# A change to a kernel

A Trainium2 kernel in raw Bass. Each change is traced through the code before it is run; then its result is given, and at the end why.

## The inputs

From the reference program:

~~~python
D_MODEL = 1024
BATCH = 1
SEQ = 2048
DEPTH = 1
D_MIX = D_MODEL
NORM_EPS = 1e-6
GLA_HEADS = 4
GLA_DK = 64
GLA_DV = 128
GLA_KW = GLA_HEADS * GLA_DK
GLA_VW = GLA_HEADS * GLA_DV
GLA_GATE_RANK = 16
GLA_TAU = 16.0
GLA_CHUNK = 64
RWKV_HEAD = 64
RWKV_W = D_MIX - GLA_VW
RWKV_HEADS = RWKV_W // RWKV_HEAD
RWKV_DECAY_RANK = 64
RWKV_A_RANK = 64
RWKV_GN_EPS = 64e-5
GLA_SPLITS = (GLA_KW, GLA_KW, GLA_VW, GLA_GATE_RANK, GLA_VW)
RWKV_SHIFT_SPLITS = (RWKV_W, RWKV_W, RWKV_W, RWKV_DECAY_RANK, RWKV_A_RANK)
GLA_IN = sum(GLA_SPLITS)
RWKV_SHIFT_W = sum(RWKV_SHIFT_SPLITS)
RWKV_IN = RWKV_SHIFT_W + RWKV_W
IN_WIDTH = GLA_IN + RWKV_IN
GRID_W = 64
CTX_LEN = 256
N_MIXERS = 3
MIX_SHORTCONV = 0
MIX_HYENA = 1
MIX_ATTN = 2
CONV_W = 3
EPS = 1e-6
HY_ORDER = 2
HY_EMB = 33
HY_BANDS = (HY_EMB - 1) // 2
HY_FILTER_HIDDEN = 64
HY_FAST_DECAY = 0.3
HY_SLOW_DECAY = 1.5
HY_TARGET = 1e-2
HEAD_DIM = 128
N_Q_HEADS = D_MODEL // HEAD_DIM
N_KV_HEADS = 2
AXIS_DIM = HEAD_DIM // 2
def setup_inputs(seed=0):
    out = dict(first_inputs(seed))
    for name, value in second_inputs(seed + 1).items():
        if name != "x":
            out[name + "_2"] = value
    return out
def setup_inputs(seed=0):
    import zlib
    import numpy as np
    out = dict(_drawn_inputs(seed))
    spreads = {}
    factors = {'gla_gate_bias': 3.004,
     'rwkv_w_up': 3.572,
     'rwkv_a0': 3.399,
     'rwkv_k_k': 2.676,
     'rwkv_ln_w': 2.889,
     'rwkv_ln_b': 6.505,
     'ada_b_2': 3.568,
     'norm_g_2': 4.091}
    for name, (base, spread) in spreads.items():
        noise = np.random.default_rng([zlib.crc32(name.encode()), seed]).standard_normal(out[name].shape)
        drawn = base * np.exp(spread * noise) if base else spread * noise
        out[name] = jnp.asarray(drawn.astype(out[name].dtype))
    for name, factor in factors.items():
        out[name] = (out[name] * factor).astype(out[name].dtype)
    return out
~~~

## The kernel

This version passes the check below. Parts that the changes do not touch are left out, as marked.

~~~python
from contextlib import ExitStack
import numpy as np
import concourse.bass as bass
from concourse import mybir
F32 = mybir.dt.float32
U32 = mybir.dt.uint32
ALU = mybir.AluOpType
ACT = mybir.ActivationFunctionType
AX = mybir.AxisListType
P = 128
T = 2048
D = 1024
KD = D // P
TT = T // P
EARLY = 4
Q = 4
QT = T // Q
# ... lines 18 to 25 left out
NE, CAP = 16, 256
# ... lines 27 to 43 left out
        s = signal if signal is not None else self.chain
        self.n[s.num] = self.n.get(s.num, 0) + 1
        instruction.then_inc(s, 1)
        self.engine.wait_ge(s, self.n[s.num])
def semaphores(nc, ctx, names):
    return {name: ctx.enter_context(nc.semaphore(f"{ctx.name}_{name}")) for name in names}
def meet(nc, s):
    numbers = [x.num for x in s.values()]
    nc.all_engine_barrier(sems_to_clear=range(min(numbers), max(numbers) + 1))
class Phase(ExitStack):
    def __init__(self, name):
        super().__init__()
# ... lines 56 to 61 stand in the diff
def rwkv(nc, k, x, norm_w_col, c_col, w_in, w_up, a_up, cols, mu_lora_col, mT):
    HP, NT, NG = 4, 16, 32
    F32R = mybir.dt.float32r
    BF16 = mybir.dt.bfloat16
    wv = w_in.rearrange("(kb p) n -> p kb n", p=P)
    with Phase("rw") as ctx:
        s = semaphores(nc, ctx, [
            "small", "ones", "silu", "derived", "x0", "x1", "x2", "x3", "xsq", "xvar", "xsd", "rstd", "scaled", "scaled_a", "x_turned", "h", "h_hi", "h_lo_p", "h_lo_v",
            "hs0", "hs1", "hs2", "hs3", "w0", "w1", "w_hi", "w_lo", "job",
            "lraw", "lmix", "lora", "tw", "sw", "ta", "cs", "pcs", "exps", "r_exp", "raw", "mixed", "kk", "kk_sq", "ssq",
            "k_forms", "r_form", "rk", "n2_part", "n2", "tg", "gate", "bonus", "pre",
            "chain_v",
            "tr", "tr_kept", "sc", "sc_half", "sc_kept", "nil", "nt0", "nt", "t_turned", "corner", "corner_kept", "t", "nil_across", "nt_raw", "t_raw", "e", "e_kept", "dt",
            "x", "x_kept", "wu", "wu_kept", "gh", "q_part", "gh_kept", "state_mm", "state", "y_in", "y_first", "y", "y_kept",
            "centred", "ysq", "yvar", "ysd", "ynorm", "out", "stored"])
# ... lines 77 to 80 left out
        wraw = [sb(nc, ctx, f"w_loaded{i}", [P, KD, P]) for i in range(NRAW)]
# ... lines 82 to 84 left out
        par = sb(nc, ctx, "head_params", [P, HP, 12])
# ... lines 86 to 92 left out
        raws = [sb(nc, ctx, f"raw{i}", [P, QT]) for i in range(2)]
# ... lines 94 to 123 left out
        x_in, hs_out = [s[f"x{i}"] for i in range(4)], [s[f"hs{i}"] for i in range(4)]
        w_raw_in = (s["w0"], s["w1"])
# ... lines 126 to 131 left out
        job, before = {}, []
# ... lines 133 to 159 left out
        with nc.Block() as block:
            @block.tensor
            def _(pe):
# ... lines 163 to 181 left out
                def product(i, name, parts):
# ... lines 183 to 187 left out
                    hi, lo = w_hi[n % 3], w_lo[n % 3]
                    for part in parts:
# ... lines 190 to 192 left out
                        for kb in range(4 * part, 4 * part + 4):
                            nc.tensor.matmul(psum, lo[:, kb, :], h_hi[:, kb, :], start=(kb == 0), stop=False)
                            nc.tensor.matmul(psum, hi[:, kb, :], h_lo[:, kb, :], start=False, stop=False)
                            mm = nc.tensor.matmul(psum, hi[:, kb, :], h_hi[:, kb, :], start=False, stop=(kb == KD - 1))
# ... lines 197 to 441 left out
            def _(sp):
                for t in range(4):
                    sp.dma_start(xt[:, t, :], x[0, t * P:(t + 1) * P, :]).then_inc(x_in[t], 16)
# ... lines 445 to 449 left out
                sp.dma_start(par[:], cols.rearrange("h p c -> p h c")).then_inc(s["small"], 16)
# ... lines 451 to 464 left out
                def load_x(q):
                    sp.wait_ge(s["h_lo_p"], 4 * q)
                    sp.wait_ge(s["h_lo_v"], 4 * q)
                    for n in range(4):
                        sp.wait_ge(hs_out[n], 32 * q)
                        sp.dma_start(xt[:, n, :], x[0, (4 * q + n) * P:(4 * q + n + 1) * P, :]).then_inc(x_in[n], 16)
                def store(i):
                    sp.wait_ge(s["out"], i + 1)
                    sp.dma_start(mT[i % HP + 4][:, i // HP * QT:(i // HP + 1) * QT], ob[:]).then_inc(s["stored"], 16)
# ... lines 474 to 478 left out
                for g in slots:
                    i, half = tile_of(g)
                    for part in range(5):
                        if half == 0 and part == 0 and 0 <= i - 4 < NT:
                            store(i - 4)
# ... lines 484 to 490 left out
                sp.wait_ge(s["stored"], 16 * NT)
# ... lines 492 to 494 left out
            def _(act):
# ... lines 496 to 503 left out
                def square_x(t):
                    act.wait_ge(x_in[t % 4], t // 4 * 16 + 16)
# ... lines 506 to 523 left out
                def keep_block(i, name):
# ... lines 525 to 527 left out
                    if name == "lr":
                        if q:
                            act.wait_ge(s["stored"], 16 * (i - 3))
# ... lines 531 to 537 left out
                    else:
                        m = ("k", "r", "v").index(name)
                        n, mu = 3 * i + m, par[:, i % HP, (1, 0, 2)[m]:(1, 0, 2)[m] + 1]
# ... lines 541 to 543 left out
                        nc.scalar.activation(carry[:, (q + 1) % 2, i % HP, m:m + 1], psum[:, QT - 1:QT], ACT.Copy, scale=mu).then_inc(s["raw"], 1)
# ... lines 545 to 570 left out
                def keys(i):
# ... lines 572 to 575 left out
                    nc.scalar.activation(kk[:], kx[:], ACT.Copy, scale=par[:, i % HP, 5:6]).then_inc(s["kk"], 1)
                    nc.scalar.activation(sq[:], kx[:], ACT.Square, scale=par[:, i % HP, 5:6]).then_inc(s["kk_sq"], 1)
# ... lines 578 to 683 left out
            def _(dve):
# ... lines 685 to 696 left out
                def keep_lo(x):
# ... lines 698 to 700 left out
                    at = (slice(None), slice(4 * b, 4 * b + 4), slice(n % 4 * P, n % 4 * P + P))
                    nc.vector.tensor_tensor(h_lo[at], staged(x), h_hi[at].bitcast(F32), ALU.subtract).then_inc(s["h_lo_v"], 1)
# ... lines 703 to 711 left out
                def mix_raw(i, name, dst):
# ... lines 713 to 715 left out
                    dve.wait_ge(s["raw"], n + 1)
# ... lines 717 to 738 left out
                def bonus_terms(i):
                    go.settle()
                    dve.wait_ge(s["ssq"], i + 1)
                    go.put(nc.vector.scalar_tensor_tensor(rk[:], r[:], par[:, i % HP, 7:8], a[:], ALU.mult, ALU.mult), s["rk"])
# ... lines 743 to 780 left out
                def keep_final(i):
                    go.settle()
                    dve.wait_ge(s["job"], job[("y", i)] + 1)
                    wait_for(dve, s["stored"], i * 16)
                    go.put(nc.vector.scalar_tensor_tensor(ob[:], psum_of(("y", i)), par[:, i % HP, 8:9], bonus[i % 3][:], ALU.mult, ALU.add), s["pre"])
                def finish(i):
                    go.settle()
                    go.put(nc.vector.scalar_tensor_tensor(ob[:], ob[:], par[:, i % HP, 9:10], sg[i % 3][:], ALU.add, ALU.mult), s["out"])
# ... lines 789 to 897 left out
                go.put(nc.vector.tensor_scalar(drv[:, :, 0:2], par[:, :, 3:5], 0.5, None, ALU.mult))
                go.put(nc.vector.tensor_scalar(drv[:, :, 2:3], par[:, :, 6:7], 0.5, None, ALU.mult))
                go.put(nc.vector.tensor_scalar(drv[:, :, 3:4], par[:, :, 6:7], -0.5, 1.0, ALU.mult, ALU.add))
                go.put(nc.vector.tensor_scalar(drv[:, :, 4:5], par[:, :, 1:2], -1.0, 1.0, ALU.mult, ALU.add))
                go.put(nc.vector.tensor_scalar(drv[:, :, 5:6], par[:, :, 0:1], -1.0, 1.0, ALU.mult, ALU.add))
                go.put(nc.vector.tensor_scalar(drv[:, :, 6:7], par[:, :, 2:3], -1.0, 1.0, ALU.mult, ALU.add))
# ... lines 904 to 952 left out
            def _(pool):
# ... lines 954 to 959 left out
                def keep_lo(x):
                    n, b = x // 2, x % 2
                    pool.wait_ge(s["h_hi"], x // 8 * 8 + 4 * b + n % 4 + 1)
                    at = (slice(None), slice(4 * b, 4 * b + 4), slice(n % 4 * P, n % 4 * P + P))
                    nc.gpsimd.tensor_tensor(h_lo[at], staged(x), h_hi[at].bitcast(F32), ALU.subtract).then_inc(s["h_lo_p"], 1)
# ... lines 965 to 1027 left out
def gla(nc, k, w_in, gate_up, gate_bias_col, norm_col, mT, ada_w, ada_b):
    F32R = mybir.dt.float32r
    wv = w_in.rearrange("(kb p) n -> p kb n", p=P)
    NU, NB = 2 * Q, 6
    with Phase("gl") as ctx:
        s = semaphores(nc, ctx, [
            "wl", "par", "wl_hi", "wl_lo", "w0", "w1", "w_hi", "w_lo", "h0", "h1", "h_hi", "h_lo", "h_free", "job",
# ... lines 1035 to 1037 left out
        wraw = [sb(nc, ctx, f"w_loaded{i}", [P, KD, P]) for i in range(2)]
# ... lines 1039 to 1068 left out
        h_in, w_raw_in, ada_in, stored = (s["h0"], s["h1"]), (s["w0"], s["w1"]), (s["ada_w0"], s["ada_w1"]), (s["stored0"], s["stored1"])
        job, before = {}, []
        def halves_of(n):
            name = blocks[n % NB]
            if name[0] == "v":
                at = (slice(None), slice(None), slice(int(name[1]) * P, int(name[1]) * P + P))
                return v_hi[at], v_lo[at]
# ... lines 1076 to 1085 left out
        with nc.Block() as block:
            @block.tensor
            def _(pe):
# ... lines 1089 to 1098 left out
                def channel_product(u, name, hi, lo, rows, first, last):
                    psum = begin((name, u))
                    for kb in range(KD):
                        if first:
                            h_ready(u, kb)
                        nc.tensor.matmul(psum[0:rows, :], lo[:, kb, :], h_hi[:, kb, :], start=(kb == 0), stop=False)
                        nc.tensor.matmul(psum[0:rows, :], hi[:, kb, :], h_lo[:, kb, :], start=False, stop=False)
                        mm = nc.tensor.matmul(psum[0:rows, :], hi[:, kb, :], h_hi[:, kb, :], start=False, stop=(kb == KD - 1))
# ... lines 1107 to 1180 left out
                for u in range(NU):
# ... lines 1182 to 1184 left out
                    if u == 0:
                        pe.wait_ge(s["par"], 64)
# ... lines 1187 to 1212 left out
            def _(sp):
# ... lines 1214 to 1233 left out
                def store(c):
                    gp, q = divmod(c, Q)
                    for h in range(2):
                        sp.wait_ge(s["out"], 2 * c + h + 1)
                        sp.dma_start(mT[2 * gp + h][:, q * QT:(q + 1) * QT], ob[h][:]).then_inc(stored[h], 16)
                sp.dma_start(wl[:], wv[:, :, GLA_LR:GLA_LR + RANK]).then_inc(s["wl"], 16)
                load_h(0, 0)
                sp.dma_start(gup[:], gate_up).then_inc(s["par"], 16)
                for g in range(2):
                    sp.dma_start(gb[:, g:g + 1], gate_bias_col[g]).then_inc(s["par"], 16)
                sp.dma_start(nw[:], norm_col).then_inc(s["par"], 16)
# ... lines 1245 to 1250 left out
                for u in range(NU):
# ... lines 1252 to 1267 left out
                    if u:
                        store(u - 1)
                ada_last(1)
                store(NU - 1)
                sp.wait_ge(s["ada_stored"], 32)
                for h in range(2):
                    sp.wait_ge(stored[h], 16 * NU)
            @block.scalar
            def _(act):
# ... lines 1277 to 1357 left out
                act.wait_ge(s["par"], 64)
# ... lines 1359 to 1404 left out
            def _(dve):
                go = Line(dve, s["chain_v"])
                def low_w(n):
                    dve.wait_ge(s["w_hi"], n + 1)
                    hi, lo = halves_of(n)
                    nc.vector.tensor_tensor(lo, wraw[n % 2][:], hi.bitcast(F32), ALU.subtract).then_inc(s["w_lo"], 1)
# ... lines 1411 to 1456 left out
                def combine(c):
# ... lines 1458 to 1463 left out
                    for h in range(2):
                        dve.wait_ge(s["mult"], 2 * c + h + 1)
                        wait_for(dve, stored[h], 16 * c)
# ... lines 1467 to 1538 left out
def is_first(t):
    return isinstance(t, int) and t == 0
def is_tile(t):
    return not isinstance(t, int) or 0 <= t < TT
class Ahead:
    def __init__(self, nc, ctx, w_in):
        F32R = mybir.dt.float32r
        shapes = [("hT", [P, KD, T]), ("x", [P, KD, EARLY * P]), ("first_w", [P, KD, P])]
        with Phase("plain") as plain:
            self.plain, self.raw, self.w_raw = [sb(nc, plain, n, shape) for n, shape in shapes]
        self.lo, self.x_hi, self.w_lo = [sb(nc, ctx, f"{n}_split", shape, F32R) for n, shape in shapes]
        self.w_hi = sb(nc, ctx, "first_w_hi", [P, KD, P], F32R)
        self.w_next = w_in.rearrange("(kb p) n -> p kb n", p=P)[:, :, D:D + P]
    def tile(self, t):
        return self.x_hi[:, :, bass.ds(t * P, P)]
    def passes(self, nc, psum, hi, lo, q):
        for kb in range(KD):
            x_hi, x_lo = self.x_hi[:, kb, q * QT:(q + 1) * QT], self.lo[:, kb, q * QT:(q + 1) * QT]
            nc.tensor.matmul(psum, lo[:, kb, :], x_hi, start=(kb == 0), stop=False)
# ... lines 1558 to 1564 stand in the diff
    wv = w.rearrange("(kb p) n -> p kb n", p=P)
    F32R = mybir.dt.float32r
    with Phase("op" if first else "oq") as ctx:
        names = ["w0", "w1", "w2", "w3", "w_hi", "w_lo", "rows", "m0", "m1", "m_hi", "m_lo", "x0", "x1", "y", "y_read", "lat", "sq", "var", "sd", "rstd",
                 "sq2", "var2", "sd2", "rstd2", "scaled", "cols", "cols_turned", "shift", "gain", "gain_row", "h", "turned", "kept", "st_lat0", "st_lat1",
                 "next_w", "next_w_hi", "next_w_lo", "x_hi", "x_lo"]
        if not first:
            names += ["logit", "largest", "less", "exp", "sum", "aff", "st_h0", "st_h1"]
        s = semaphores(nc, ctx, names)
# ... lines 1574 to 1580 stand in the diff
        junk = sb(nc, ctx, "square", [P, D])
        stat = sb(nc, ctx, "stat", [P, 2, 8])
        row_a = sb(nc, ctx, "row_a", [P, D])
        raw = [raw[0], raw[1], h[:].rearrange("p a (b n) -> p (a b) n", n=512), raw[0]]
        early = [False]
        w_hi, w_lo = [sb(nc, ctx, n, [P, KD, D], F32R) for n in ("w_hi", "w_lo")]
        m_hi, m_lo = [[sb(nc, ctx, f"{n}{i}", [P, KD, P], F32R) for i in range(2)] for n in ("m_hi", "m_lo")]
        if first:
            gain, shift, g_sb = [sb(nc, ctx, n, [P, KD]) for n in ("gain1", "shift1", "norm_g_cols")]
            cols = sb(nc, ctx, "mod_cols", [2 * KD, P])
        if not first:
            gated = sb(nc, ctx, "gated", [P, D])
# ... lines 1593 to 1595 left out
            lg = sb(nc, ctx, "softmax", [P, 2, NE])
            ls = sb(nc, ctx, "softmax_stat", [P, 2, 4])
            router = sb(nc, ctx, "router", [P, KD, NE])
        ROWS = 32 if first else 96
        bank = k.bank
        m_in, x_in, st_lat = (s["m0"], s["m1"]), (s["x0"], s["x1"]), (s["st_lat0"], s["st_lat1"])
        st_h = None if first else (s["st_h0"], s["st_h1"])
        half = lambda b: slice(b * 512, (b + 1) * 512)
        hidden = ahead.plain if first else None
        quarter = lambda c: (slice(None), slice(c % 2 * 4, c % 2 * 4 + 4), half(c // 2))
        loaded = (s["w0"], s["w1"], s["w2"], s["w3"])
# ... lines 1607 to 1617 stand in the diff
                    sp.dma_start(cols[:], cols_dram).then_inc(s["cols"], 16)
                    sp.dma_start(row_a[:], norm_row.to_broadcast([P, D])).then_inc(s["rows"], 16)
# ... lines 1620 to 1625 stand in the diff
                    sp.dma_start(gated[:], norm_row.to_broadcast([P, D])).then_inc(s["rows"], 16)
# ... lines 1627 to 1633 stand in the diff
                        sp.wait_ge(s["lat"], t)
                        sp.dma_start(store[at(t - 1), :], x[:, 1 - odd, :]).then_inc(st_lat[1 - odd], 16)
                        if not first:
                            sp.wait_ge(s["h"], t)
                            sp.dma_start(k.h2[at(t - 1), :], h[:, 1 - odd, :]).then_inc(st_h[1 - odd], 16)
                    if is_tile(t + 1):
                        if is_tile(t - 1):
                            sp.wait_ge(st_lat[1 - odd], (pair + odd) * 16)
                            sp.wait_ge(s["h"], t)
                        sp.dma_start(x[:, 1 - odd, :], resid[at(t + 1), :]).then_inc(x_in[1 - odd], 16)
                each_step(sp, step)
# ... lines 1645 to 1649 left out
            def _(pe):
# ... lines 1651 to 1659 left out
                def step(t, odd, pair):
                    if is_tile(t):
# ... lines 1662 to 1667 left out
                    if first and isinstance(t, int) and TT <= t < TT + EARLY // 4:
                        q = t - TT
                        pe.wait_ge(s["x_lo"], EARLY)
                        pe.wait_ge(s["next_w_lo"], 1)
                        pe.wait_ge(s["y_read"], 2 * TT - 3 + q)
                        ahead.passes(nc, bank[q][:], ahead.w_hi, ahead.w_lo, q)
                    if is_tile(t - 2):
# ... lines 1675 to 1683 left out
                    if is_tile(t):
                        product(t, odd, 1)
                    if not first:
                        if is_tile(t - 2):
                            pe.wait_ge(s["kept"], 2 * t - 2)
                            wait_for(pe, s["exp"], t - 2)
                            for kb in range(KD):
                                mm = nc.tensor.matmul(bank[6][:, 0:NE], hT2[:, kb, :], router[:, kb, :], start=(kb == 0), stop=(kb == KD - 1))
                            mm.then_inc(s["logit"], 1)
                each_step(pe, step, early)
            @block.scalar
            def _(act):
                def split(t, odd, pair):
                    act.wait_ge(m_in[odd], pair * 16 + 16)
                    wait_for(act, s["y"], 2 * t - 2)
                    nc.scalar.activation(m_hi[odd][:], mt[odd][:], ACT.Copy).then_inc(s["m_hi"], 1)
                def root_mean(t, odd, c, sq, var, sd):
# ... lines 1701 to 1711 stand in the diff
                        split(t + 1, 1 - odd, pair + odd)
                    if not first and is_tile(t - 3):
                        act.wait_ge(s["less"], t - 2)
                        wait_for(act, s["aff"], t - 4)
                        nc.scalar.activation(lg[:, 1 - odd, :], bank[6][:, 0:NE], ACT.Exp, bias=ls[:, 1 - odd, 0:1],
                                             accum_out=ls[:, 1 - odd, 1:2]).then_inc(s["exp"], 1)
                    if is_tile(t):
                        if first:
                            act.wait_ge(s["y_read"], 2 * t + 2)
                        else:
                            act.wait_ge(s["lat"], t + 1)
                        wait_for(act, s["sq2"] if first else s["sq"], t)
                        root_mean(t, odd, 0, s["sq"], s["var"], s["sd"])
                        if first and early[0] and is_tile(t - 2):
                            act.wait_ge(s["kept"], 2 * t - 2)
                            nc.scalar.activation(ahead.tile(t - 2), hidden[:, :, at(t - 2)], ACT.Copy).then_inc(s["x_hi"], 1)
                        if first and isinstance(t, int) and t == 3:
                            act.wait_ge(s["next_w"], 16)
                            nc.scalar.activation(ahead.w_hi[:], ahead.w_raw[:], ACT.Copy).then_inc(s["next_w_hi"], 1)
                        if first:
                            act.wait_ge(s["lat"], t + 1)
# ... lines 1733 to 1735 left out
            def _(dve):
                def split(t, odd):
                    dve.wait_ge(s["m_hi"], t + 1)
                    nc.vector.tensor_tensor(m_lo[odd][:], mt[odd][:], m_hi[odd][:].bitcast(F32), ALU.subtract).then_inc(s["m_lo"], 1)
# ... lines 1740 to 1745 left out
                def keep(t):
                    for b in range(2):
                        dve.wait_ge(s["turned"], 2 * t + b + 1)
                        if first:
                            for j in range(4):
                                kb = 4 * b + j
                                ins = nc.vector.tensor_scalar(hidden[:, kb, at(t)], bank[4 + b][:, j * P:(j + 1) * P],
# ... lines 1753 to 1757 left out
                def softmax(t, odd, pair):
# ... lines 1759 to 1765 left out
                    nc.vector.tensor_scalar(turn_dst[:, odd, :].rearrange("p t e -> p (t e)")[:, bass.ds(pair * NE, NE)], lg[:, odd, :], ls[:, odd, 3:4], None, ALU.mult).then_inc(s["aff"], 1)
                for c in range(4):
                    dve.wait_ge(s["w_hi"], c + 1)
                    nc.vector.tensor_tensor(w_lo[quarter(c)], raw[c], w_hi[quarter(c)].bitcast(F32), ALU.subtract).then_inc(s["w_lo"], 1)
# ... lines 1770 to 1773 left out
                if not first:
                    nc.vector.scalar_tensor_tensor(row_g[:], row_g[:], 1.0, gated[:], ALU.add, ALU.mult).then_inc(s["gain_row"], 1)
                    dve.wait_ge(s["gain_row"], 1)
                def step(t, odd, pair):
                    if is_tile(t + 1):
# ... lines 1779 to 1785 left out
                    for b in range(2):
                        if is_tile(t):
                            if b == 0:
                                dve.wait_ge(x_in[odd], pair * 16 + 16)
# ... lines 1790 to 1792 left out
                            else:
                                wait_for(dve, s["lat"], t)
                                nc.vector.tensor_tensor(gated[:, half(b)], bank[2 * odd + b][:], row_a[:, half(b)], ALU.mult).then_inc(s["y_read"], 1)
                        if b == 0:
                            if is_tile(t - 2):
                                keep(t - 2)
                            if not first and is_tile(t - 3):
                                softmax(t - 3, 1 - odd, pair - 2 + odd)
                    if is_tile(t):
                        if not first:
                            dve.wait_ge(s["y_read"], 2 * t + 2)
                            nc.vector.tensor_tensor(x[:, odd, :], x[:, odd, :], gated[:], ALU.add).then_inc(s["lat"], 1)
                    if is_tile(t):
                        inverse_root(t, odd, 0, s["sq"], s["var"], s["sd"], s["rstd"])
                        if first:
                            nc.vector.scalar_tensor_tensor(x[:, odd, :], x[:, odd, :], stat[:, odd, 3:4], row_a[:], ALU.mult, ALU.mult).then_inc(s["lat"], 1)
                            inverse_root(t, odd, 4, s["sq2"], s["var2"], s["sd2"], s["rstd2"])
                        wait_for(dve, s["turned"], 2 * t - 2)
                        if first:
                            nc.vector.tensor_scalar(h[:, odd, :], x[:, odd, :], stat[:, odd, 7:8], None, ALU.mult).then_inc(s["h"], 1)
                            if early[0] and is_tile(t - 2):
                                dve.wait_ge(s["x_hi"], t - 1)
                                nc.vector.tensor_tensor(ahead.lo[:, :, at(t - 2)], hidden[:, :, at(t - 2)], ahead.tile(t - 2).bitcast(F32), ALU.subtract).then_inc(s["x_lo"], 1)
                            if isinstance(t, int) and t == 3:
                                dve.wait_ge(s["next_w_hi"], 1)
                                nc.vector.tensor_tensor(ahead.w_lo[:], ahead.w_raw[:], ahead.w_hi[:].bitcast(F32), ALU.subtract).then_inc(s["next_w_lo"], 1)
                        else:
                            if is_tile(t - 2):
                                dve.wait_ge(st_h[odd], pair * 16)
                            nc.vector.scalar_tensor_tensor(h[:, odd, :], x[:, odd, :], stat[:, odd, 3:4], row_g[:], ALU.mult, ALU.mult).then_inc(s["scaled"], 1)
                            dve.wait_ge(s["scaled"], t + 1)
# ... lines 1824 to 1839 stand in the diff
        AT = (D, 2 * D, 0)
        loads = (s["w0"], s["w1"], s["w2"])
        of = lambda q: slice(q * QT, (q + 1) * QT)
        DONE = EARLY // 4
        x_hi = [ahead.x_hi[:, :, of(q)] for q in range(DONE)] + [x[:] for x in late]
        plain, hT = ahead.plain, ahead.lo
        def split_hi(act, cb, i):
            act.wait_ge(loads[i], cb * 16 + (16 if i else 0))
            nc.scalar.activation(w_hi[i][:], raw[i][:], ACT.Copy).then_inc(s["hi"], 1)
        def split_lo(dve, cb, i):
            dve.wait_ge(s["hi"], cb * 3 + i)
            nc.vector.tensor_tensor(w_lo[i][:], raw[i][:], w_hi[i][:].bitcast(F32), ALU.subtract).then_inc(s["lo"], 1)
        with nc.Block() as block:
            @block.sync
            def _(sp):
                for i in range(1, 3):
                    sp.dma_start(raw[i][:], wv[:, :, AT[i]:AT[i] + P]).then_inc(loads[i], 16)
                sp.dma_start(cw[:].rearrange("p (b c) -> p b c", c=3), conv_col.rearrange("b p c -> p b c")).then_inc(s["par"], 16)
                def store(cb):
                    sp.wait_ge(s["out"], cb * Q + Q)
                    sp.dma_start(zT[cb], acc[:]).then_inc(s["stored"], 16)
                with sp.Fori(0, KD - 1) as cb:
                    for i in range(3):
# ... lines 1863 to 1870 stand in the diff
                    for i in range(3):
                        wait_for(pe, s["lo"], cb * 3 + i)
                        for q in range(Q):
                            if is_first(cb) and i == 0 and q < DONE:
                                continue
                            if i == 0:
                                wait_for(pe, s["out"], cb * Q)
                            elif i == 1:
                                wait_for(pe, s["gated"], cb * Q)
                            else:
                                pe.wait_ge(s["c_kept"], cb * Q + q + 1)
                            for kb in range(KD):
                                if is_first(cb) and i == 0 and kb % (KD // 2) == 0:
                                    pe.wait_ge(s["x_lo"], 2 * (q - DONE) + kb // (KD // 2) + 1)
                                psum, x = bank[4 * (i % 2) + q][:], x_hi[q][:, kb, :]
                                nc.tensor.matmul(psum, w_lo[i][:, kb, :], x, start=(kb == 0), stop=False)
                                nc.tensor.matmul(psum, w_hi[i][:, kb, :], hT[:, kb, of(q)], start=False, stop=False)
# ... lines 1888 to 1893 left out
            def _(act):
                for q in range(DONE, Q):
                    for kb in (slice(0, KD // 2), slice(KD // 2, KD)):
                        nc.scalar.activation(x_hi[q][:, kb, :], plain[:, kb, of(q)], ACT.Copy).then_inc(s["x_hi"], 1)
                split_hi(act, 0, 1)
                split_hi(act, 0, 2)
                def turn(cb, last):
                    wait_for(act, s["conv"], cb * 3)
                    for q in range(Q):
                        wait_for(act, s["u"], cb * 3 * Q + q + 1 - DONE)
                        nc.scalar.activation(gv[:, 1 + q * QT:1 + (q + 1) * QT], bank[q][:], ACT.Copy).then_inc(s["c_kept"], 1)
# ... lines 1905 to 1912 left out
            def _(dve):
                nc.vector.memset(gv[:, 0:1], 0.0).then_inc(s["edges"], 1)
                nc.vector.memset(gv[:, T + 1:T + 2], 0.0).then_inc(s["edges"], 1)
                for q in range(DONE, Q):
                    for n, kb in enumerate((slice(0, KD // 2), slice(KD // 2, KD))):
                        dve.wait_ge(s["x_hi"], 2 * (q - DONE) + n + 1)
                        nc.vector.tensor_tensor(hT[:, kb, of(q)], plain[:, kb, of(q)], x_hi[q][:, kb, :].bitcast(F32), ALU.subtract).then_inc(s["x_lo"], 1)
                split_lo(dve, 0, 1)
                split_lo(dve, 0, 2)
                dve.wait_ge(s["par"], 16)
                dve.wait_ge(s["edges"], 2)
                def turn(cb, last):
                    if not last:
                        split_lo(dve, cb + 1, 0)
                    for q in range(Q):
                        dve.wait_ge(s["c_kept"], cb * Q + q + 1)
                        dve.wait_ge(s["u"], (cb * 3 + 1) * Q + q + 1 - DONE)
                        qs = slice(1 + q * QT, 1 + (q + 1) * QT)
                        nc.vector.tensor_tensor(gv[:, qs], gv[:, qs], bank[4 + q][:], ALU.mult).then_inc(s["gated"], 1)
                    wait_for(dve, s["stored"], cb * 16)
                    dve.wait_ge(s["gated"], cb * Q + Q)
                    tap = lambda c: cw[:, bass.ds(cb * 3 + c, 1)]
                    nc.vector.tensor_scalar(acc[:], gv[:, 0:T], tap(0), None, ALU.mult).then_inc(s["conv"], 1)
                    for c in (1, 2):
                        dve.wait_ge(s["conv"], cb * 3 + c)
                        nc.vector.scalar_tensor_tensor(acc[:], gv[:, c:T + c], tap(c), acc[:], ALU.mult, ALU.add).then_inc(s["conv"], 1)
                    if not last:
                        split_lo(dve, cb + 1, 1)
                    dve.wait_ge(s["conv"], cb * 3 + 3)
                    for q in range(Q):
                        dve.wait_ge(s["u"], (cb * 3 + 2) * Q + q + 1 - DONE)
                        nc.vector.tensor_tensor(acc[:, of(q)], acc[:, of(q)], bank[q][:], ALU.mult).then_inc(s["out"], 1)
# ... lines 1945 to 1951 left out
def choose(nc, k, aff, made, scratch, marks, beside):
    ROUNDS = 8
    BF16 = mybir.dt.bfloat16
    with Phase("ch") as ctx:
        s = semaphores(nc, ctx, ["consts", "chain_v", "spread", "counted", "summed", "listed", "before", "placed", "turned"])
        same = sb(nc, ctx, "same_expert", [P, 2 * P])
        seg, hi, key, gt, eq, gs, qs, pick = [scratch[:, n // 4, n % 4 * 256:n % 4 * 256 + 256] for n in range(8)]
# ... lines 1959 to 1969 left out
        with nc.Block() as block:
            @block.sync
            def _(sp):
# ... lines 1973 to 1975 left out
            def _(act):
                beside.scalar(act)
            @block.vector
            def _(dve):
                go = Line(dve, s["chain_v"])
                tokens = aff[:].rearrange("p h s e -> p (h s) e")
# ... lines 1982 to 2025 left out
                go(nc.vector.tensor_copy(hi, bits[:]))
                search(hi, 0)
                go(nc.vector.tensor_scalar(bits[:], seg.bitcast(U32), 32767, None, ALU.bitwise_and))
                go(nc.vector.tensor_scalar(key, bits[:], 1.0, None, ALU.add))
                go(nc.vector.scalar_tensor_tensor(key, hi, low[:, 0:1], key, ALU.is_equal, ALU.mult))
                go(nc.vector.tensor_scalar(gt, hi, low[:, 0:1], 65536.0, ALU.is_gt, ALU.mult))
# ... lines 2032 to 2049 left out
                nc.vector.tensor_copy(made.at[:].rearrange("p t e -> p (t e)"), bank[2][:, 0:256]).then_inc(made.s["at"], 1)
                made.first(dve)
            @block.tensor
            def _(pe):
                for h in range(2):
                    mm = nc.tensor.transpose(bank[0][:, h * P:(h + 1) * P], aff[:, h, :, :].rearrange("p s e -> p (s e)"), k.ident)
# ... lines 2056 to 2070 left out
class Choice:
    def __init__(self, nc, ctx, k, s, idx_all, gate_all):
        self.nc, self.k, self.s = nc, k, s
        self.at = sb(nc, ctx, "place_in_list", [P, TT, NE])
# ... lines 2075 to 2083 left out
    def begin(self, dve, e):
        nc, s = self.nc, self.s
        wait_for(dve, s["listed"], e)
        nc.vector.tensor_copy(self.at_now[:], self.at[:, :, bass.ds(e, 1)].rearrange("p t e -> p (t e)")).then_inc(s["now"], 1)
# ... lines 2088 to 2104 left out
    def first(self, dve):
        dve.wait_ge(self.s["at"], 1)
# ... lines 2107 to 2111 left out
def experts(nc, k, wg, wu, wd, aff, idx_all, gate_all, out):
# ... lines 2113 to 2115 left out
    CH, LOADED, SPLIT, W = 12, 4, 6, KD * 256
    F32R = mybir.dt.float32r
    with Phase("ex") as ctx:
        s = semaphores(nc, ctx, ["row", "load0", "load1", "load2", "load3", "hi", "lo", "used", "turned", "x_hi", "x_lo", "gu", "silu",
                                 "hid", "hid_hi", "hid_lo", "y", "ys", "idx", "gates", "consts", "parts", "at", "now", "hot", "listed", "chosen", "gate"])
        gathered = [ctx.enter_context(nc.semaphore(f"gathered{h}")) for h in range(2)]
        sent = [ctx.enter_context(nc.semaphore(f"sent{h}")) for h in range(2)]
        mark = sb(nc, ctx, "mark", [P, 1])
        raw = sb(nc, ctx, "w_loaded", [P, LOADED, W])
# ... lines 2125 to 2127 left out
        x_hi = sb(nc, ctx, "x_hi", [P, KD, CAP], F32R)
        x_lo = sb(nc, ctx, "x_lo", [P, KD, CAP], F32R)
# ... lines 2130 to 2142 left out
        def load(sp, e, c):
            views = (gv, uv) if c < CH else (gv[1:], uv[1:])
            c = c % CH
            dst = raw[:, c % LOADED, :]
# ... lines 2147 to 2153 left out
        def split_hi(act, e, c):
            act.wait_ge(loads[c % LOADED], e * 48 + 16 * (c // LOADED + 1))
            nc.scalar.activation(w_hi[c % SPLIT][:], raw[:, c % LOADED, :], ACT.Copy).then_inc(s["hi"], 1)
        def split_lo(dve, e, c):
            dve.wait_ge(s["hi"], e * CH + c + 1)
            nc.vector.tensor_tensor(w_lo[c % SPLIT][:], raw[:, c % LOADED, :], w_hi[c % SPLIT][:].bitcast(F32), ALU.subtract).then_inc(s["lo"], 1)
# ... lines 2160 to 2174 left out
        class Beside:
            def sync(self, sp):
                sp.dma_start(made.place[:], k.mask_in[:, k.row_at:k.row_at + 2 * TT]).then_inc(s["consts"], 16)
                for c in range(SPLIT):
                    if c >= LOADED:
                        sp.wait_ge(s["lo"], c - LOADED + 1)
                    load(sp, 0, c)
                sp.dma_start(g2[:], k.ada_dram[1:2, 2 * D:3 * D].to_broadcast([P, D])).then_inc(s["row"], 16)
# ... lines 2183 to 2185 left out
            def vector(self, dve, r):
                c, piece = divmod(r - 3, 3)
                if 0 <= c < LOADED:
                    of = slice(piece * 704, min(piece * 704 + 704, W))
                    if piece == 0:
                        dve.wait_ge(s["hi"], c + 1)
                    ins = nc.vector.tensor_tensor(w_lo[c][:, of], raw[:, c, of], w_hi[c][:, of].bitcast(F32), ALU.subtract)
                    if piece == 2:
                        ins.then_inc(s["lo"], 1)
        choose(nc, k, aff, made, xg, sl, Beside())
        with nc.Block() as block:
            @block.sync
            def _(sp):
                def turn(e, last, c0=0):
                    for c in range(c0, CH - LOADED if last else CH):
                        sp.wait_ge(s["lo"], e * CH + c + 1)
# ... lines 2202 to 2207 left out
            def _(pool):
# ... lines 2209 to 2237 left out
            def _(pe):
# ... lines 2239 to 2241 left out
                def turn(e, last):
                    pe.wait_ge(s["x_lo"], e * 4 + 4)
                    for f in range(KD):
# ... lines 2245 to 2250 left out
                        for half in range(2):
                            c = 2 * q + half
                            if f % 2 == 0:
                                pe.wait_ge(s["lo"], e * CH + c + 1)
                            for kb in range(KD):
                                o = kb * 256 + (f % 2) * P
                                mm = passes(bank[2 * (f % 2) + half][:, 0:CAP], w_hi[c % SPLIT][:, o:o + P], w_lo[c % SPLIT][:, o:o + P],
                                            x_hi[:, kb, :], x_lo[:, kb, :], kb == 0, kb == KD - 1)
# ... lines 2259 to 2267 left out
                    for f in range(KD):
                        c = 8 + f // 2
                        pe.wait_ge(s["hid_lo"], e * KD + f + 1)
                        if f % 2 == 0:
                            pe.wait_ge(s["lo"], e * CH + c + 1)
# ... lines 2273 to 2284 left out
            def _(act):
                def keep(n, at, src):
                    nc.scalar.activation(x_hi[at], src, ACT.Copy).then_inc(s["x_hi"], 1)
                def first(n, at, src):
                    act.wait_ge(s["turned"], n + 1)
                    keep(n, at, src)
                each_turned(first)
                def turn(e, last):
# ... lines 2293 to 2304 left out
                    if not last:
                        def following(n, at, src):
                            act.wait_ge(s["turned"], e * 4 + 5 + n)
                            keep(n, at, src)
# ... lines 2309 to 2316 left out
            def _(dve):
                nc.vector.memset(ys[:], 0.0).then_inc(s["ys"], 1)
                dve.wait_ge(s["row"], 16)
                def keep(n, at, src):
                    nc.vector.tensor_tensor(x_lo[at], src, x_hi[at].bitcast(F32), ALU.subtract).then_inc(s["x_lo"], 1)
                def first(n, at, src):
                    dve.wait_ge(s["x_hi"], n + 1)
                    keep(n, at, src)
# ... lines 2325 to 2327 left out
                def turn(e, last):
# ... lines 2329 to 2347 left out
                    if not last:
                        def following(n, at, src):
                            dve.wait_ge(s["x_hi"], e * 4 + 5 + n)
                            keep(n, at, src)
# ... lines 2352 to 2368 left out
def mask_constants():
# ... lines 2370 to 2383 left out
    place, at, cols = {}, 0, []
    for name in MASKS:
        a = parts[name].astype(np.float32)
        place[name] = (at, a.shape[1])
        at += a.shape[1]
        cols.append(a)
    return np.ascontiguousarray(np.concatenate(cols, 1)), place, at
def hybrid_conv_moe(nc, x, norm_w_col, w_in, gate_up, gate_bias_col, gla_norm_col, mu_lora_col, w_up, a_up,
                    rwkv_cols, w_out, final_norm, c_col, ada_w, ada_b, ada_b_col, norm_g, norm_g_col,
                    sc_w_in, sc_conv_col, sc_w_out, router, wg, wu, wd, masks, out):
    _, place, _ = mask_constants()
# ... lines 2395 to 2400 left out
    lat = nc.dram_tensor("lat_dram", [T, D], F32).ap()
    mT = nc.dram_tensor("merged_dram", [KD, P, T], F32).ap()
    zT = nc.dram_tensor("z_dram", [KD, P, T], F32).ap()
# ... lines 2404 to 2406 left out
    k.bank = [k.psum[:, i * 512:(i + 1) * 512] for i in range(8)]
    with Phase("mixers") as top:
        k.mask_sb = sb(nc, top, "masks", [P, width])
        k.mask = lambda name: k.mask_sb[:, place[name][0]:place[name][0] + place[name][1]]
        k.ident = k.mask_sb[:, 0:P]
        k.ones = sb(nc, top, "ones", [P, C])
        k.chunk_ones = k.ones
        k.c_sb = sb(nc, top, "c_cols", [P, KD])
        rwkv(nc, k, x, norm_w_col, c_col, w_in[0], w_up[0], a_up[0], rwkv_cols, mu_lora_col, mT)
        gla(nc, k, w_in[0], gate_up[0], gate_bias_col, gla_norm_col, mT, ada_w[0], ada_b)
        hidden = top.enter_context(Phase("hidden"))
# ... lines 2418 to 2431 stand in the diff
    col = lambda v, n: np.ascontiguousarray(v.reshape(n, P).T)
    mu = f("rwkv_mu")[0]
    hp = lambda v: v.reshape(4, P)
    zero = np.zeros((4, P), np.float32)
    params = [hp(mu[0:512]), hp(mu[512:1024]), hp(mu[1024:1536]), hp(f("rwkv_w0")[0]), hp(f("rwkv_a0")[0]),
              hp(f("rwkv_k_k")[0]), hp(f("rwkv_k_a")[0]), hp(f("rwkv_r_k")[0].reshape(-1)),
              hp(f("rwkv_ln_w")[0]), hp(f("rwkv_ln_b")[0]), zero, zero]
    ada_b = f("ada_b_2")
    return {
        "x": f("x"), "norm_w_col": col(f("norm_w")[0], KD), "w_in": f("w_in"), "gate_up": f("gla_gate_up"),
        "gate_bias_col": np.ascontiguousarray(f("gla_gate_bias")[0].reshape(2, P, 1)),
        "gla_norm_col": np.ascontiguousarray(f("gla_norm_w")[0].reshape(P, 1)),
        "mu_lora_col": np.ascontiguousarray(mu[1536:1664].reshape(P, 1)), "w_up": f("rwkv_w_up"), "a_up": f("rwkv_a_up"),
        "rwkv_cols": np.ascontiguousarray(np.stack(params, -1)), "w_out": f("w_out"),
        "final_norm": np.ascontiguousarray(f("final_norm_w").reshape(1, D)), "c_col": col(f("c_2")[0], KD),
        "ada_w": f("ada_w_2"), "ada_b": ada_b, "ada_b_col": col(ada_b[0, 0:2 * D], 2 * KD), "norm_g": f("norm_g_2"),
        "norm_g_col": col(f("norm_g_2")[0, 0], KD), "sc_w_in": f("sc_w_in_2"),
        "sc_conv_col": np.ascontiguousarray(f("sc_conv_2")[0].reshape(3, KD, P).transpose(1, 2, 0)),
        "sc_w_out": f("sc_w_out_2"), "router": np.ascontiguousarray(f("moe_router_2")[0]),
        "wg": f("moe_w_gate_2"), "wu": f("moe_w_up_2"), "wd": f("moe_w_down_2"), "masks": mask_constants()[0],
    }
def kernel(**inputs):
# ... lines 2454 to 2457 left out
    for name, a in lay_out(inputs).items():
        arrays[f"in_{name}"] = a
        args.append(nc.dram_tensor(f"in_{name}", a.shape, mybir.dt.from_np(a.dtype), kind="ExternalInput").ap())
# ... lines 2461 to 2464 left out
~~~

## The check

Each version is built for the chip and then run in the instruction-level simulator with its race detector on. The run must end, and the outputs must be finite and agree with the reference within bounds. A version can fail by a data race, a semaphore race, a deadlock, NaN or inf, wrong values, a read of memory that it has not written, or a refusal by the build. The simulator fills memory that was never written with NaN and refuses most reads of bytes that still belong to an earlier tile. The race detector takes semaphore waits and drains, with what follows from them, as order. Queue order serves between TensorE's matmuls and transposes, except in the row-tile case below; on another engine it does not order a compute instruction's write after an earlier compute instruction's read, whatever the distance. It also counts as data races, when nothing orders them, two engines on one PSUM bank and 32-partition quadrant, reads included; two matmuls from different row tiles of one tiling mode into one bank and quadrant; and two Pool instructions in which different Q7 cores both read or both write the same 16 partitions, the cores being counted from each operand's start partition. A wait on an engine's compute instruction covers its earlier compute instructions. Most reads of SBUF or PSUM bytes last written under another tensor's name are refused, padding included.

## Change 1, to the kernel above

~~~diff
--- before.py
+++ after.py
@@ -56,6 +56,8 @@
         self.name = name
 def sb(nc, ctx, name, shape, dt=F32):
     return ctx.enter_context(nc.sbuf_tensor(f"{ctx.name}_{name}", shape, dt))
+def sb_end(nc, ctx, name, shape, dt=F32):
+    return ctx.enter_context(nc.sbuf_tensor(f"{ctx.name}_{name}", shape, dt, side="right"))
 def wait_for(engine, semaphore, value):
     if not isinstance(value, int) or value > 0:
         engine.wait_ge(semaphore, value)
@@ -1558,7 +1560,7 @@
             nc.tensor.matmul(psum, hi[:, kb, :], x_lo, start=False, stop=False)
             mm = nc.tensor.matmul(psum, hi[:, kb, :], x_hi, start=False, stop=(kb == KD - 1))
         return mm
-def out_product(nc, k, mT, w, resid, gate_row, norm_row, scale_row, shift_row, store, turn_dst, g_col, cols_dram, final, ahead=None):
+def out_product(nc, k, mT, w, resid, gate_row, norm_row, scale_row, shift_row, store, turn_dst, g_col, cols_dram, final, ahead=None, next_w=None):
     first = final is not None
     mv = mT.rearrange("kb p t -> p kb t")
     at = lambda t: bass.ds(t * P, P)
@@ -1574,7 +1576,7 @@
         if first:
             raw = [ahead.raw[:, 4 * i:4 * i + 4, :] for i in range(2)]
         else:
-            raw = [sb(nc, ctx, f"w_loaded{i}", [P, 4, 512])[:] for i in range(2)]
+            raw = next_w
         mt = [sb(nc, ctx, f"m_tile{i}", [P, KD, P]) for i in range(2)]
         x = sb(nc, ctx, "x_tile", [P, 2, D])
         h = sb(nc, ctx, "h_tile", [P, 2, D])
@@ -1607,11 +1609,13 @@
         with nc.Block() as block:
             @block.sync
             def _(sp):
-                for c in range(4):
+                if not first:
+                    sp.dma_start(mt[0][:], mv[:, :, at(0)]).then_inc(m_in[0], 16)
+                for c in range(0 if first else 2, 4):
                     if c == 3:
                         sp.wait_ge(s["w_lo"], 1)
                     sp.dma_start(raw[c], wv[quarter(c)]).then_inc(loaded[c], 16)
-                    if c == 0:
+                    if first and c == 0:
                         sp.dma_start(mt[0][:], mv[:, :, at(0)]).then_inc(m_in[0], 16)
                         sp.dma_start(x[:, 0, :], resid[at(0), :]).then_inc(x_in[0], 16)
                 if first:
@@ -1620,6 +1624,8 @@
                     sp.dma_start(g_sb[:], g_col).then_inc(s["rows"], 16)
                     sp.dma_start(ahead.w_raw[:], ahead.w_next).then_inc(s["next_w"], 16)
                 else:
+                    sp.dma_start(mt[1][:], mv[:, :, at(1)]).then_inc(m_in[1], 16)
+                    sp.dma_start(x[:, 0, :], resid[at(0), :]).then_inc(x_in[0], 16)
                     sp.dma_start(k.ident, k.mask_in[:, 0:P]).then_inc(s["rows"], 16)
                     sp.dma_start(row_a[:], gate_row.to_broadcast([P, D])).then_inc(s["rows"], 16)
                     sp.dma_start(row_g[:], scale_row.to_broadcast([P, D])).then_inc(s["rows"], 16)
@@ -1627,7 +1633,7 @@
                     sp.dma_start(row_s[:], shift_row.to_broadcast([P, D])).then_inc(s["rows"], 16)
                     sp.dma_start(router[:], k.router.rearrange("(kb p) n -> p kb n", p=P)).then_inc(s["rows"], 16)
                 def step(t, odd, pair):
-                    if is_tile(t + 1):
+                    if is_tile(t + 1) and (first or not is_first(t)):
                         wait_for(sp, s["m_lo"], t)
                         sp.dma_start(mt[1 - odd][:], mv[:, :, at(t + 1)]).then_inc(m_in[1 - odd], 16)
                     if is_tile(t - 1):
@@ -1701,11 +1707,13 @@
                     nc.scalar.activation(junk[:], x[:, odd, :], ACT.Square, accum_out=stat[:, odd, c:c + 1]).then_inc(sq, 1)
                     act.wait_ge(var, t + 1)
                     nc.scalar.activation(stat[:, odd, c + 2:c + 3], stat[:, odd, c + 1:c + 2], ACT.Sqrt).then_inc(sd, 1)
-                act.wait_ge(loaded[0], 16)
+                if first:
+                    act.wait_ge(loaded[0], 16)
                 nc.scalar.activation(w_hi[quarter(0)], raw[0], ACT.Copy).then_inc(s["w_hi"], 1)
                 split(0, 0, 0)
                 for c in range(1, 4):
-                    act.wait_ge(loaded[c], 16)
+                    if first or c > 1:
+                        act.wait_ge(loaded[c], 16)
                     nc.scalar.activation(w_hi[quarter(c)], raw[c], ACT.Copy).then_inc(s["w_hi"], 1)
                 def step(t, odd, pair):
                     if is_tile(t + 1):
@@ -1824,16 +1832,17 @@
                             nc.vector.tensor_tensor(h[:, odd, :], h[:, odd, :], row_s[:], ALU.add).then_inc(s["h"], 1)
                 each_step(dve, step, early)
         meet(nc, s)
-def short_conv(nc, k, ahead, w_in, conv_col, zT):
+def short_conv(nc, k, ahead, w_in, conv_col, zT, w_out, next_w):
     wv = w_in.rearrange("(kb p) n -> p kb n", p=P)
     F32R = mybir.dt.float32r
     with Phase("sc") as ctx:
-        s = semaphores(nc, ctx, ["w0", "w1", "w2", "par", "x_hi", "x_lo", "hi", "lo", "u", "c_kept", "edges", "gated", "conv", "out", "stored"])
+        s = semaphores(nc, ctx, ["w0", "w1", "w2", "par", "x_hi", "x_lo", "hi", "lo", "u", "c_kept", "edges", "gated", "conv", "out", "stored", "next_w"])
         raw = [sb(nc, ctx, f"w_loaded{i}", [P, KD, P]) for i in range(3)]
         w_hi = [ahead.w_hi] + [sb(nc, ctx, f"w_hi{i}", [P, KD, P], F32R) for i in range(1, 3)]
         w_lo = [ahead.w_lo] + [sb(nc, ctx, f"w_lo{i}", [P, KD, P], F32R) for i in range(1, 3)]
         late = [sb(nc, ctx, f"x_hi{q}", [P, KD, QT], F32R) for q in range(EARLY // 4, Q)]
         cw = sb(nc, ctx, "conv_cols", [P, KD * 3])
+        w_next = w_out.rearrange("(kb p) n -> p kb n", p=P)
         gv = sb(nc, ctx, "gated", [P, T + 2])
         acc = sb(nc, ctx, "conv", [P, T])
         bank = k.bank
@@ -1863,8 +1872,13 @@
                         wait_for(sp, s["lo"], cb * 3 + i)
                         sp.dma_start(raw[i][:], wv[:, :, bass.ds(cb * P + (AT[i] + P), P)]).then_inc(loads[i], 16)
                     store(cb)
-                store(KD - 1)
-                sp.wait_ge(s["stored"], KD * 16)
+                for i in range(2):
+                    sp.dma_start(next_w[i], w_next[:, 4 * i:4 * i + 4, 0:512]).then_inc(s["next_w"], 16)
+                for q in range(Q):
+                    sp.wait_ge(s["out"], (KD - 1) * Q + q + 1)
+                    sp.dma_start(zT[KD - 1][:, of(q)], acc[:, of(q)]).then_inc(s["stored"], 16)
+                sp.wait_ge(s["next_w"], 32)
+                sp.wait_ge(s["stored"], (KD - 1 + Q) * 16)
             @block.tensor
             def _(pe):
                 def turn(cb):
@@ -2418,14 +2432,17 @@
         ahead = Ahead(nc, hidden, sc_w_in[0])
         row = lambda n: k.ada_dram[n // 3:n // 3 + 1, n % 3 * D:n % 3 * D + D]
         out_product(nc, k, mT, w_out[0], x[0], None, final_norm, None, None, lat, None, norm_g_col, k.ada_dram[0:1, 0:2 * D].rearrange("o (b p) -> (o b) p", p=P), True, ahead)
-        short_conv(nc, k, ahead, sc_w_in[0], sc_conv_col, zT)
+        next_phase = Phase("next")
+        next_w = [sb_end(nc, next_phase, f"w{i}", [P, 4, 512])[:] for i in range(2)]
+        short_conv(nc, k, ahead, sc_w_in[0], sc_conv_col, zT, sc_w_out[0], next_w)
     with Phase("moe") as top:
         mask2 = sb(nc, top, "ident2", [P, P])
         aff = sb(nc, top, "affinity", [P, 2, TT // 2, NE])
         idx_all = sb(nc, top, "idx_all", [P, 2 * NE])
         gate_all = sb(nc, top, "gate_all", [P, 2 * NE])
         k.ident = mask2[:]
-        out_product(nc, k, zT, sc_w_out[0], lat, row(2), norm_g[0, 1:2, :], row(4), row(3), out[0], aff, None, None, None)
+        out_product(nc, k, zT, sc_w_out[0], lat, row(2), norm_g[0, 1:2, :], row(4), row(3), out[0], aff, None, None, None, next_w=next_w)
+        next_phase.close()
         experts(nc, k, wg, wu, wd, aff, idx_all, gate_all, out[0])
 def lay_out(inputs):
     f = lambda name: np.ascontiguousarray(inputs[name])
~~~

### Trace

1. The hunks, in order.
- `sb_end`: a new helper that allocates SBUF with `side="right"`.
- `out_product` takes `next_w`; in the second call `raw = next_w`, so `raw[0]`, `raw[1]` and `raw[3]` (alias of `raw[0]`) are the new buffers.
- SP prologue, second call: `mt[0]` is loaded first, quarters 0 and 1 are not loaded, `mt[1]` and `x[:, 0, :]` are loaded after quarter 3. Semaphores `m0`, `m1`, `x0`, `w0`..`w3`, `w_lo`.
- SP `step`: the load of `mt[1]` at t = 0 is skipped in the second call, with its `wait_for(sp, s["m_lo"], t)`.
- ACT: the waits on `loaded[0]` and `loaded[1]` are dropped in the second call.
- `short_conv`: new semaphore `next_w`, view `w_next`, two DMAs into `next_w[i]`, the last store of `acc` split into four quarters, final waits `next_w >= 32` and `stored >= 176`.
- Top level: `next_phase` holds two [128, 4, 512] fp32 buffers from before `short_conv` until after the second `out_product`.

2. Do the prefetched slices equal the quarters they replace? `quarter(c)` is kb `c % 2 * 4 .. +4`, columns `half(c // 2)`. Quarter 0 is kb 0:4, columns 0:512; quarter 1 is kb 4:8, columns 0:512. The prefetch reads `w_next[:, 4 * i:4 * i + 4, 0:512]` for i = 0, 1, from `sc_w_out[0]`, the `w` of the second call, with the same rearrange. Both match. The DMA is fp32 to fp32 from SP, so no cast is asked.

3. Who orders the prefetch before ACT's first read of `raw[0]`? The removed waits are `loaded[0] >= 16` and `loaded[1] >= 16`. SP now runs `sp.wait_ge(s["next_w"], 32)` in `short_conv`. Two DMAs share that semaphore, but 32 is their full sum; the Trainium skill, "DMA: Bandwidth & Descriptors", states that only the full increment means the data has landed and warns against partial counts on a shared semaphore. No partial wait exists here. The end of `short_conv` is left out, so its barrier is not printed. The reuse of SBUF by the `moe` phase already needs an all-engine meeting there; the printed lines show nothing that removes it. `next_w` is last in the phase's list, so `meet`'s range `min..max + 1` would clear it. DVE's read of `raw[c]` follows `w_hi >= c + 1`, which follows ACT's read.

4. Names and bytes. The buffers are written as `next_w0` and `next_w1` and read under the same handles. Nothing touches them before the DMA. They are allocated after the first `out_product` has ended in `meet(nc, s)`, so earlier users of those bytes are ordered before the write. No read of foreign bytes appears.

5. The reload of `raw[3] = raw[0]`. At c = 3 SP waits `w_lo >= 1` before overwriting `next_w0`. `w_lo` first rises on DVE's subtract of `raw[0]`, which waited `w_hi >= 1`, raised by ACT's copy of `raw[0]`. Both readers are covered. Can the chain block? ACT's first copy now has no wait; DVE waits only on it among the printed lines; so `w_lo` reaches 1 without SP. Then ACT does `split(0, 0, 0)`, waiting `m0 >= 16`; that DMA is SP's first instruction. c = 1 needs nothing, c = 2 waits `w2 >= 16`, c = 3 waits `w3 >= 16`; SP issues both. `w0` and `w1` stay 0 with no waiter left in the printed lines.

6. Counts on `m_in`. `split(t)` waits `m_in[odd] >= pair * 16 + 16`. Tile 0: `m0` = 16 from the prologue. Tile 1: `m1` = 16, now from the prologue; the step at t = 0 skips its load, given that `is_first(t)` sees the integer 0. `each_step` is left out; the uses of `is_first` and `isinstance(t, int)` show edge steps unrolled as integers, and `is_tile(t - 1)` must be false at t = 0, which requires an integer. At t = 1 SP waits `m_lo >= 1` and loads tile 2 into `mt[0]`: `m0` = 32, wait 1·16 + 16 = 32. At t = 2 it waits `m_lo >= 2`, after DVE's read of `mt[1]` for tile 1, and loads tile 3: `m1` = 32. At t = 14 tile 15 brings `m1` to 128 = 7·16 + 16. The skipped wait was `m_lo >= 0`, which `wait_for` never emitted. `mt[1]` has no earlier user in the phase.

7. `x[:, 0, :]` is now loaded after the `w_lo >= 1` wait. DVE waits `x0 >= 16` in step 0, after its four `w_lo` subtracts, so its first subtract does not depend on that load. `x0` still gets one increment in the prologue. No cycle forms.

8. The split store. With cb = 7, DVE's products raise `out` to 29, 30, 31, 32 for q = 0..3, each writing `acc[:, of(q)]` only. SP waits `out >= 28 + q + 1` and reads the same quarter, while DVE writes later, disjoint quarters. The earlier conv writes to all of `acc` precede on DVE and were waited for by `conv >= cb * 3 + 3`; a wait on the product covers them.

9. Can `stored` be met by different increments? DVE waits `stored >= cb * 16`, at most 112 at cb = 7. Stores 0..6 give 112. The first quarter store is issued only after `out >= 29`, which DVE raises after passing the 112 wait, so no new increment can fill that count. SP's final wait is (7 + 4)·16 = 176 = 112 + 64, the full total. All of `zT[7]` has therefore landed before the phase ends and `mv` is read.

10. Position of the prefetch on SP: after the `Fori` loop, whose last act is `store(6)`, and before the waits on `out`. It waits on nothing and touches no buffer of the loop.

11. Space in `short_conv`, per partition. `Ahead`: `plain` is closed before the split tensors are allocated, so the two sets can overlap: 64 + 16 + 4 = 84 KiB, plus `first_w_hi` 4 KiB = 88 KiB. Phase `sc`: `raw` 12, `w_hi`/`w_lo` 16, `late` 3·16 = 48, `gv` 8200 B, `acc` 8 KiB, `cw` 96 B: about 92.1 KiB. Sum 180.1 KiB, plus the new 16 KiB = 196.1 KiB. The Trainium skill, "SBUF — State Buffer", gives about 208 KiB usable. That leaves about 12 KiB for `masks`, `ones` and `c_cols`; the widths of `masks` and `ones` are left out, so the total cannot be closed. In the second `out_product` the 16 KiB replace the two `w_loaded` buffers, and `next_phase.close()` frees them before `experts`.

12. Allocation order. `next_phase` outlives `mixers` and closes inside `moe`; it holds the only right-side tensors, so that side is freed in its own order. The Trainium skill does not say how `side="right"` is handled by the builder.

13. Weighing. No printed line gives a race, a short count or a cycle. The riskiest new access is ACT's unwaited read of `raw[0]` and `raw[1]`, closed by `sp.wait_ge(s["next_w"], 32)` with the meeting at the phase's end. The open risk is a build refusal for space in step 11. The version is expected to pass.

Verdict before the run: it passes the check (chance of passing: 80 in 100).

### Result

The version passed the check.

## Why change 1 passed

A near version read memory that it had not written, or went out of bounds:

~~~text
RuntimeError: Attempt to read data for sbuf tensor oq_w_loaded0 (id: 171) accessed memory that's potentially conflicting with
  - sc_next_w0 (line 60, 
~~~

From that version to this one (the hunks that bear on the fault; 3 others are left out):

~~~diff
--- before.py
+++ after.py
@@ -1577,5 +1577,5 @@
             raw = [ahead.raw[:, 4 * i:4 * i + 4, :] for i in range(2)]
         else:
-            raw = [sb_end(nc, ctx, f"w_loaded{i}", [P, 4, 512])[:] for i in range(2)]
+            raw = next_w
         mt = [sb(nc, ctx, f"m_tile{i}", [P, KD, P]) for i in range(2)]
         x = sb(nc, ctx, "x_tile", [P, 2, D])
@@ -1843,5 +1843,4 @@
         late = [sb(nc, ctx, f"x_hi{q}", [P, KD, QT], F32R) for q in range(EARLY // 4, Q)]
         cw = sb(nc, ctx, "conv_cols", [P, KD * 3])
-        next_w = [sb_end(nc, ctx, f"next_w{i}", [P, 4, 512]) for i in range(2)]
         w_next = w_out.rearrange("(kb p) n -> p kb n", p=P)
         gv = sb(nc, ctx, "gated", [P, T + 2])
@@ -2434,5 +2433,7 @@
         row = lambda n: k.ada_dram[n // 3:n // 3 + 1, n % 3 * D:n % 3 * D + D]
         out_product(nc, k, mT, w_out[0], x[0], None, final_norm, None, None, lat, None, norm_g_col, k.ada_dram[0:1, 0:2 * D].rearrange("o (b p) -> (o b) p", p=P), True, ahead)
-        short_conv(nc, k, ahead, sc_w_in[0], sc_conv_col, zT, sc_w_out[0])
+        next_phase = Phase("next")
+        next_w = [sb_end(nc, next_phase, f"w{i}", [P, 4, 512])[:] for i in range(2)]
+        short_conv(nc, k, ahead, sc_w_in[0], sc_conv_col, zT, sc_w_out[0], next_w)
     with Phase("moe") as top:
         mask2 = sb(nc, top, "ident2", [P, P])
@@ -2441,5 +2442,6 @@
         gate_all = sb(nc, top, "gate_all", [P, 2 * NE])
         k.ident = mask2[:]
-        out_product(nc, k, zT, sc_w_out[0], lat, row(2), norm_g[0, 1:2, :], row(4), row(3), out[0], aff, None, None, None)
+        out_product(nc, k, zT, sc_w_out[0], lat, row(2), norm_g[0, 1:2, :], row(4), row(3), out[0], aff, None, None, None, next_w=next_w)
+        next_phase.close()
         experts(nc, k, wg, wu, wd, aff, idx_all, gate_all, out[0])
 def lay_out(inputs):
~~~

The change loads two quarters of `sc_w_out[0]` in one phase and reads them in the next. The weak point is ACT's copy of `raw[0]`, which in the second call no longer waits on `loaded[0]`.

Order: `sp.wait_ge(s["next_w"], 32)` is the full count of the two DMAs. The end of `short_conv` is left out; the pass shows that the simulator found the read ordered.

Name: `next_w = [sb_end(nc, next_phase, f"w{i}", [P, 4, 512])[:] for i in range(2)]` allocates once, in a phase that outlives `short_conv`. `raw = next_w` makes writer and reader the same tensor.

The near version allocated `next_w{i}` in phase `sc`, released it at that phase's end, and allocated `w_loaded{i}` with `sb_end` in phase `oq`, apparently counting on the same addresses. In the second call quarters 0 and 1 are never loaded, so `oq_w_loaded0` was read while its bytes were last written as `sc_next_w0`, the pair in the message. The reader is likely ACT's copy of `raw[0]`; the message does not name it. In the kernel before the change, `w_loaded0` was filled under its own name and `loaded[0]` was waited for.

The rule comes from the check and the message: most reads of SBUF or PSUM bytes last written under another tensor's name are refused, this one included. On a chip: not run.

The trace in hindsight. The forecast was right. Step 4 decided it: the buffers are written and read under the same handles, which is what the near version lacked. Step 3 closed the order with `next_w >= 32`.



Step 3 rested on the left-out barrier of `short_conv`, step 5 on PE and DVE lines left out, and step 6 on the left-out `each_step` passing the integer 0. The pass settles these for the simulator. It also settles the build doubts: space in step 11 (196.1 KiB plus unprinted mask widths) and the handling of `side="right"` and `next_phase.close()` in step 12.

To carry over. When a load is moved into an earlier phase, check that the later reader uses the very tensor the DMA wrote, allocated in a scope that spans both phases, not a new name at the same address. Check too that the full DMA count is waited for before the earlier phase ends.
